# A change to a kernel

A Trainium2 kernel in raw Bass. Each change is traced through the code before it is run; then its result is given, and at the end why.

## The inputs

From the reference program:

~~~python
D_MODEL = 1024
BATCH = 1
SEQ = 1024
DEPTH = 1
CHUNK = 64
POOL_WIDTH = 512
POOL_WINDOWS = (2, 4, 8, 16)
POOL_GROUPS = len(POOL_WINDOWS)
POOL_GROUP_DIM = POOL_WIDTH // POOL_GROUPS
HEAD_DIM = 64
N_Q_HEADS = 8
N_KV_HEADS = 2
GQA_GROUP = N_Q_HEADS // N_KV_HEADS
WINDOW = 128
WINDOW_CHUNKS = WINDOW // CHUNK
ROPE_THETA = 500000.0
ROT_DIM = HEAD_DIM // 4
Q_WIDTH = N_Q_HEADS * HEAD_DIM
KV_WIDTH = N_KV_HEADS * HEAD_DIM
IN_WIDTH = POOL_WIDTH + Q_WIDTH + 2 * KV_WIDTH + 2 * D_MODEL
SPLITS = (POOL_WIDTH,
          POOL_WIDTH + Q_WIDTH,
          POOL_WIDTH + Q_WIDTH + KV_WIDTH,
          POOL_WIDTH + Q_WIDTH + 2 * KV_WIDTH,
          POOL_WIDTH + Q_WIDTH + 2 * KV_WIDTH + D_MODEL)
PEER_HEADS = 8
PEER_QDIM = 256
PEER_HALF = PEER_QDIM // 2
N_KEYS = 128
N_EXPERTS = N_KEYS * N_KEYS
PEER_TOPK = 16
PEER_BLOCK = 128
EPS = 1e-6
kernel_name = "chunk_causal_pool_swa_peer_hybrid"
_drawn_inputs = setup_inputs
def setup_inputs(seed: int = 0) -> dict:
    key = jax.random.key(seed)
    ks = jax.random.split(key, 17)
    f32 = jnp.float32
    n = lambda k, shape: jax.random.normal(k, shape, f32)
    return {
        "x": n(ks[0], (BATCH, SEQ, D_MODEL)),
        "g_mix": 1.0 + 0.02 * n(ks[1], (DEPTH, D_MODEL)),
        "w_in": n(ks[2], (DEPTH, D_MODEL, IN_WIDTH)) * D_MODEL ** -0.5,
        "w_pool_grp": n(ks[3], (DEPTH, POOL_GROUPS, POOL_GROUP_DIM, POOL_GROUP_DIM)) * POOL_GROUP_DIM ** -0.5,
        "pool_scale": 1.0 + 0.02 * n(ks[4], (DEPTH, POOL_WIDTH)),
        "attn_sinks": 0.5 * n(ks[5], (DEPTH, N_Q_HEADS)),
        "w_branch_pool": n(ks[6], (DEPTH, POOL_WIDTH, D_MODEL)) * POOL_WIDTH ** -0.5,
        "w_branch_attn": n(ks[7], (DEPTH, Q_WIDTH, D_MODEL)) * Q_WIDTH ** -0.5,
        "w_out": n(ks[8], (DEPTH, D_MODEL, D_MODEL)) * D_MODEL ** -0.5,
        "g_ffn": 1.0 + 0.02 * n(ks[9], (DEPTH, D_MODEL)),
        "w_peer_q": n(ks[10], (DEPTH, D_MODEL, PEER_HEADS * PEER_QDIM)) * D_MODEL ** -0.5,
        "peer_keys_1": n(ks[11], (DEPTH, N_KEYS, PEER_HALF)) * PEER_HALF ** -0.5,
        "peer_keys_2": n(ks[12], (DEPTH, N_KEYS, PEER_HALF)) * PEER_HALF ** -0.5,
        "expert_down": n(ks[13], (DEPTH, N_EXPERTS, D_MODEL)) * D_MODEL ** -0.5,
        "expert_up": n(ks[14], (DEPTH, N_EXPERTS, D_MODEL)) * PEER_HEADS ** -0.5,
        "g_final": 1.0 + 0.02 * n(ks[15], (D_MODEL,)),
    }
def setup_inputs(seed=0):
    import zlib
    import numpy as np
    out = dict(_drawn_inputs(seed))
    spreads = {}
    factors = {'g_mix': 2.83, 'pool_scale': 9.47, 'attn_sinks': 64.0, 'g_final': 23.536, 'g_ffn': 22.391}
    for name, (base, spread) in spreads.items():
        noise = np.random.default_rng([zlib.crc32(name.encode()), seed]).standard_normal(out[name].shape)
        drawn = base * np.exp(spread * noise) if base else spread * noise
        out[name] = __import__('jax').numpy.asarray(drawn.astype(out[name].dtype))
    for name, factor in factors.items():
        out[name] = (out[name] * factor).astype(out[name].dtype)
    return out
~~~

## The kernel

This version passes the check below. Parts that the changes do not touch are left out, as marked.

~~~python
from contextlib import ExitStack
import concourse.bass as bass
from concourse import mybir
import numpy as np
P = 128
D = 1024
KD = D // P
T = 1024
TG = 512
NG = T // TG
TT = TG // P
NBLK = T // P
# ... lines 13 to 17 left out
CH = 64
PH = 8
NK = 128
NPAIR = NK // 2
TOPK = 16
NSEL = PH * TOPK
EPS = 1e-6
DB = 3
ND = NBLK - DB
DT = ND * P
LEAD = (TT - DB) * P
DENSE = [*range(TT, NBLK), *range(DB, TT)]
SPLIT = ((0, 2), (2, ND))
# ... lines 31 to 33 left out
NBANK = 8
# ... lines 35 to 37 left out
U32 = mybir.dt.uint32
# ... lines 39 to 48 left out
C_IDENT = 0
C_PERM = C_IDENT + P
C_IOTA = C_PERM + P
NCONST = C_IOTA + P
# ... lines 53 to 58 left out
PRE = list(range(4, NPAIR, 10))
NPRE = 2 * len(PRE)
# ... lines 61 to 65 left out
FIRST_LATE = min(LATE.values())
# ... lines 67 to 110 left out
def bank_before():
    last, before = {}, {}
    for job, n in BANK_OF.items():
        before[job] = last.get(n)
        last[n] = job
    return before
BEFORE = bank_before()
NORMS = [(g, n) for g in range(NG) for n in range(2)]
ROOTS = {norm: ((0,), (1,), (2,), (3,)) for norm in NORMS}
ROOTS[0, 0] = ((0, 1), (2, 3))
ROOTS[1, 0] = ((0, 1, 2, 3),)
SCALES = {norm: ("dve", "dve", "act", "both") for norm in NORMS}
SCALES[0, 0] = ("dve", "pool", "act", "dve")
SCALES[1, 0] = ("act", "act", "act", "act")
def roots_until(g, n, t):
    before = sum(len(ROOTS[norm]) for norm in NORMS[:NORMS.index((g, n))])
    return before + [t in of for of in ROOTS[g, n]].index(True) + 1
def scales_until(engine, g, n, t):
    of = [who for norm in NORMS[:NORMS.index((g, n))] for who in SCALES[norm]] + list(SCALES[g, n][:t + 1])
# ... lines 130 to 132 left out
def mixer(nc, io, scr):
    with ExitStack() as ctx:
        room = (nc.sbuf_base + 31) // 32 * 32
        taken = [0]
        def place(name, shape, dt=F32, at=None):
            size = 4
            for n in shape[1:]:
                size *= n
            if at is None:
                at = taken[0]
                taken[0] += (size + 31) // 32 * 32
            return nc.alloc_sbuf_tensor_at(f"m_{name}", shape, dt, offset=room + at)
        def here():
            return taken[0]
        def sem(name):
            return ctx.enter_context(nc.semaphore(name))
        banks = [ctx.enter_context(nc.psum_tensor(f"bank{i}", [P, 512], F32)) for i in range(NBANK)]
        at_h = here()
        h = place("h", [P, ND, D])
        hlo = place("hlo", [P, ND, D], F32R, at_h)
        hT = place("hT", [P, KD, ND, P], F32R)
        end_h = room + here()
        const = place("const", [P, NCONST])
        sel_all = place("sel", [P, 2, ND, NSEL])
        gate_all = place("gate", [P, ND, NSEL])
        at_cols = here()
        end_choice = room + here()
        sel, gate = sel_all[:, :, 0:TT], gate_all[:, 0:TT]
# ... lines 161 to 182 left out
        zr = place("zr", [P, 2, TG])
        rot = place("rot", [P, 2, TG])
        yalo = place("yalo", [P, 4, TG], F32R, at_zr)
        at_q = here()
        q4 = place("q4", [P, 4, TG])
        mhi_of = [place("mhi0", [P, KD // 2, TG], F32R, at_q), place("mhi1", [P, KD // 2, TG], F32R, at_pT)]
# ... lines 189 to 194 stand in the diff
        vT_end = place("vT_end", [P, CH])
        v = place("v", [P, 2, TT, P], F32, at_h + 4 * TT * D)
        at_pr = here()
        pr = [place(f"pr{i}", [P, NH, P]) for i in range(2)]
        at_prT = here()
        prT = place("prT", [P, NH, P])
# ... lines 201 to 211 left out
        itop = place("itop", [P, 2, TT, TOPK], U32)
# ... lines 213 to 215 left out
        ctop_kept = place("ctop", [P, TT, TOPK], U32)
        cij = place("cij", [P, 2, TT, TOPK], U32)
        cijf_kept = place("cijf", [P, 2, TT, TOPK])
        spot = place("spot", [P, 2, TT, TOPK])
        gsm = place("gsm", [P, TT, PH])
        eidx = place("eidx", [P, TT, NSEL], I32)
        assert room + taken[0] <= nc.sbuf_usable_end, room + taken[0] - nc.sbuf_usable_end
        s12 = [place(f"s12_{i}", [P, 2, 2, TT, P], F32, at) for i, at in enumerate((at_pooled, at_yaT, at_sg, at_prT))]
        hits = [place(f"hits{i}", [P, TT * TOPK, TOPK], F32, at) for i, at in enumerate((at_sums, at_pr))]
        vlate = [place(f"vlate{i}", [P, TT, 2, TOPK], F32, at_gffn + 512 * i) for i in range(4)]
        ilate = [place(f"ilate{i}", [P, 2, TT, TOPK], U32, at_gffn + 2048 + 512 * i) for i in range(4)]
        hits_late = [hits[0], place("hits_late", [P, TT * TOPK, TOPK], F32, at_rope)]
        ident = const[:, C_IDENT:C_IDENT + P]
        temps = banks[TEMPS]
        first_now = temps[:, 0:TT * TOPK].rearrange("p (t k) -> p t k", t=TT)
        ctop_now = temps[:, 64:64 + TT * TOPK].bitcast(U32).rearrange("p (t k) -> p t k", t=TT)
        itop_now = temps[:, 128:128 + 2 * TT * TOPK].bitcast(U32).rearrange("p (i t k) -> p i t k", i=2, t=TT)
# ... lines 233 to 276 left out
        topk_done = sem("topk_done")
        hit_ready = sem("hit_ready")
        chosen = sem("chosen")
# ... lines 280 to 282 left out
        lead_in, lead_high, lead_low = sem("lead_in"), sem("lead_high"), sem("lead_low")
        pre_done, pre_kept = sem("pre_done"), sem("pre_kept")
        pre_out = [sem(f"pre_out{i}") for i in range(2)]
        last_chosen = sem("last_chosen")
        sel_turned, sel_kept = sem("sel_turned"), sem("sel_kept")
# ... lines 288 to 312 left out
        for m in range(KD):
            for i, name in enumerate(("gp", "ga")):
                frees[name, m] = (sig_ready, 2 * m + 1 + i, 2 * KD) if m > 1 else (early_kept, 2 * m + 1 + i, TT)
            frees["bp", m] = frees["ba", m] = (merged, m + 1, KD)
        for n in range(2 * PH):
            frees["pq", n] = (qd_ready, n + 1, 2 * PH)
# ... lines 319 to 324 stand in the diff
            return pr[t % 2][:, 4 * kv:4 * kv + 4]
        def scaled_place(g, n, t):
            return junk[t][:] if (g, n) == (1, 0) else h[:, t]
        def wait_scaled(eng, g, n, t):
            for engine, done in h_by.items():
# ... lines 330 to 332 left out
        def part_scaled(engine, g, n, t):
            who = SCALES[g, n][t]
            if who != "both":
                return slice(0, D)
            return slice(0, D // 2) if engine == "act" else slice(D // 2, D)
# ... lines 338 to 341 left out
        def wait_used(eng, n):
            g, i = divmod(n, NTILE)
            tile = TILES[i]
            if g == NG:
# ... lines 346 to 352 left out
        def _(sp):
# ... lines 354 to 356 left out
            def load_tile(n):
# ... lines 358 to 360 left out
                src = io["tiles"][i] if g < NG else io["downT"][2 * PRE[i // 2] + i % 2]
                sp.dma_start(raw[:, n % RING], src).then_inc(tile_in[n % RING], 16)
            load_x(0)
            for dst, src in ((const, io["const"]), (vecs, io["vecs"])):
                sp.dma_start(dst[:], src).then_inc(consts_in, 16)
# ... lines 366 to 369 left out
            for dst, src in ((wgrp, io["wgrp"]), (keys, io["keys"]), (gffn, io["gffn"])):
                sp.dma_start(dst[:], src).then_inc(late_in, 16)
            for g in range(NG):
                for i in range(NTILE):
# ... lines 374 to 383 left out
                    if i == TILE["pq", 6] and g + 1 == NG:
# ... lines 385 to 388 left out
                        sp.dma_start(x[:, 0], scr["h2T"]).then_inc(lead_in, 16)
                        sp.wait_ge(choice_out, 64)
                        sp.dma_start(sel_all[:, 0, TT], scr["sel1"][DB]).then_inc(lead_in, 16)
                        sp.dma_start(sel_all[:, 1, TT], scr["sel2"][DB]).then_inc(lead_in, 16)
                        sp.dma_start(gate_all[:, TT], scr["gate"][DB]).then_inc(lead_in, 16)
# ... lines 394 to 402 left out
            for i in range(NPRE):
                if NG * NTILE + RING + i < LAST:
                    load_tile(NG * NTILE + RING + i)
                sp.wait_ge(pre_kept, i + 1)
# ... lines 407 to 410 left out
            sp.wait_ge(lead_in, 64)
            for i in range(2):
                sp.wait_ge(pre_out[i], 8 * NPRE)
        @block.tensor
        def _(pe):
            pe.sem_inc(job_full, NJ)
            pe.wait_ge(consts_in, 16 * 2)
            for g in range(NG):
                def begin(*job):
                    before = BEFORE[job]
# ... lines 421 to 425 left out
                    if BANK_OF[job] == TEMPS and job[0] == "xo":
                        pe.wait_ge(pr_ready, (g + 1) * 2 * TT)
                        if g:
                            pe.wait_ge(hit_ready, 2 * g * PH)
# ... lines 430 to 513 left out
                for t in range(TT):
# ... lines 515 to 527 left out
                    for c in range(2):
                        of = slice(c * CH, (c + 1) * CH)
# ... lines 530 to 549 left out
                def out_term(k, t, n):
                    out = begin("xo", t, n) if k == 0 else bank("xo", t, n)
                    ts, ds = slice(t * P, (t + 1) * P), slice(n * 512, (n + 1) * 512)
# ... lines 553 to 562 left out
                for of, ks in (((0, 1), range(SPLIT_OUT, KD - 1)), ((0, 1), (KD - 1,)), ((2,), range(SPLIT_OUT, KD))):
                    weights("out", ks[-1])
                    for t in of:
# ... lines 566 to 578 left out
                def against_keys(n):
                    out = begin("ss", n)
                    pe.wait_ge(qd_ready, g * 2 * PH + n + 1)
                    for t in range(TT):
                        ins = nc.tensor.matmul(out[:, t * P:(t + 1) * P], qd[:, n % 4, t * P:(t + 1) * P],
                                               keys[:, n % 2], start=True, stop=True)
                    ins.then_inc(job_full, 1)
                project(("pq", 0), ("pq", 0), half=1)
                for n in range(2 * PH):
                    if n + 1 < 2 * PH:
                        project(("pq", n + 1), ("pq", n + 1))
# ... lines 590 to 595 stand in the diff
                pe.wait_ge(w_low, n + 1)
# ... lines 597 to 621 stand in the diff
            def tile_high(to):
                while made[0] < min(to, LAST):
                    n = made[0]
                    act.wait_ge(tile_in[n % RING], 16 * (n // RING + 1))
                    if n >= RING:
                        wait_used(act, n - RING)
                    nc.scalar.activation(whi[:, n % RING], raw[:, n % RING], ACT.Copy).then_inc(w_high, 1)
# ... lines 629 to 631 left out
            def root(g, n, of):
                act.wait_ge(var_ready, roots_until(g, n, of[0]))
                at = slice(of[0], of[-1] + 1)
                nc.scalar.activation(std[:, at], var[:, at], ACT.Sqrt).then_inc(std_ready, 1)
            def scaled(g, n, t):
                act.wait_ge(rinv_ready, roots_until(g, n, t))
                ds = part_scaled("act", g, n, t)
                nc.scalar.activation(scaled_place(g, n, t)[:, ds], x[:, t, ds], ACT.Copy,
                                     scale=rinv[:, t:t + 1]).then_inc(h_by["act"], 1)
            def sqrt_soon(of):
                nc.scalar.activation(small[:, 20:21], of, ACT.Sqrt, scale=0.0)
            def turned(g, n, ks=range(KD)):
                for k in ks:
# ... lines 645 to 647 left out
                    nc.scalar.activation(hT[:, k, 0:TT], by_tile(bank(*job)[:]), ACT.Copy, scale=gain).then_inc(hT_ready, 1)
                    if n and g == 0:
                        nc.scalar.activation(h32[:, k], bank(*job)[:, TG - LEAD:], ACT.Copy, scale=gain).then_inc(h32_ready, 1)
            def keep_raw(g, i, *job):
# ... lines 652 to 654 left out
                nc.scalar.activation(zr[:, i % 2], bank(*job)[:], ACT.Copy).then_inc(raw_ready, 1)
            def gates_exp(g):
                act.wait_ge(garg_ready, g + 1)
                nc.scalar.activation(gate[:], gate[:], ACT.Exp).then_inc(gexp_ready, 1)
# ... lines 659 to 672 left out
            nc.scalar.activation(mask[:], mask_in_f32[:], ACT.Copy).then_inc(mask_ready, 1)
            act.wait_ge(zeroed, 1)
            for g in range(NG):
# ... lines 676 to 678 left out
                for j in range(NPOOL):
# ... lines 680 to 682 left out
                    nc.scalar.activation(pT[:, j, PAD:], bank("p", j)[:], ACT.Copy).then_inc(p_ready, 1)
# ... lines 684 to 689 left out
                nc.scalar.activation(vT[:, 0:CH], vT_end[:], ACT.Copy).then_inc(vT_begun, 1)
                nc.scalar.activation(vT[:, CH:], bank("v")[:], ACT.Copy)
                act.wait_ge(vT_begun, g + 1)
                nc.scalar.activation(vT_end[:], bank("v")[:, TG - CH:], ACT.Copy).then_inc(vT_kept, 1)
                after("v")
                for j in range(4):
                    keep_raw(g, 1 + j, "q", j)
                    after("q", j)
                    if j == 0:
                        for c in range(2):
                            wait_job(act, g, "vT", c)
                            nc.scalar.activation(v[:, c].rearrange("p t c -> p (t c)"), bank("vT", c)[:], ACT.Copy).then_inc(v_ready, 1)
                def expon(t):
# ... lines 703 to 706 left out
                    if t == 0 and g:
                        act.wait_ge(chosen, FIRST_LATE)
# ... lines 709 to 711 left out
                    for hd in range(NH):
                        src = bank("sc", t, hd // 4)[:, hd % 4 * P:(hd % 4 + 1) * P]
                        nc.scalar.activation(pr_of(t, hd // 4)[:, hd % 4], src, ACT.Exp, bias=negm[:, hd:hd + 1], scale=HD ** -0.5,
                                             accum_out=rs[t % 2][:, hd:hd + 1]).then_inc(exp_ready, 1)
                def keep_early(t):
                    wait_job(act, g, *EARLY[t])
                    nc.scalar.activation(sg[:, t // 2, t % 2], bank(*EARLY[t])[:], ACT.Copy).then_inc(early_kept, 1)
# ... lines 719 to 723 left out
                for t in range(TT):
# ... lines 725 to 728 left out
                    nc.scalar.activation(yaT[:, :, t * P:(t + 1) * P],
                                         bank("pv", t)[:].rearrange("p (j c) -> p j c", j=4), ACT.Copy).then_inc(yaT_ready, 1)
# ... lines 731 to 734 left out
                def merge_high(m):
# ... lines 736 to 740 left out
                    nc.scalar.activation(mhi(m), sg[:, m % 2, 0], ACT.Copy).then_inc(m_high, 1)
                for m in range(KD):
                    for i, n in enumerate(("gp", "ga")):
                        src = sg[:, m, i] if m < 2 else bank(n, m)[:]
# ... lines 745 to 749 left out
                        nc.scalar.activation(sg[:, m % 2, i], src, ACT.Sigmoid).then_inc(sig_ready, 1)
# ... lines 751 to 773 left out
                def keep_q(n):
# ... lines 775 to 777 left out
                    nc.scalar.activation(qd[:, n % 4], bank("pq", n)[:], ACT.Copy).then_inc(qd_ready, 1)
                    after("pq", n)
                more = g + 1 < NG
                keep_q(0)
                for n in range(2 * PH):
                    if n + 1 < 2 * PH:
# ... lines 784 to 787 left out
                    nc.scalar.activation(s12[n // 4][:, n // 2 % 2, n % 2].rearrange("p t c -> p (t c)"), bank("ss", n)[:],
                                         ACT.Copy).then_inc(ss_ready, 1)
# ... lines 790 to 797 left out
                        for t in {12: (0, 1), 13: (2, 3)}.get(n, ()):
                            scaled(g + 1, 0, t)
                    if not more and n == 7:
                        act.wait_ge(lead_in, 64)
                        nc.scalar.activation(hT[:, :, TT], x[:, 0].rearrange("p (k n) -> p k n", k=KD),
# ... lines 803 to 810 stand in the diff
                    act.wait_ge(pre_out[i % 2], 16 * (i // 2))
                for half, (a, b) in enumerate(SPLIT):
# ... lines 813 to 823 stand in the diff
            def link(ins):
                own[0] += 1
                ins.then_inc(pool_own, 1)
                pool.wait_ge(pool_own, own[0])
            def tile_low(to):
                while made[0] < min(to, LAST):
                    n = made[0]
                    pool.wait_ge(w_high, n + 1)
                    nc.gpsimd.tensor_tensor(wlo[:, n % RING], raw[:, n % RING], whi[:, n % RING].bitcast(F32),
                                            ALU.subtract).then_inc(w_low, 1)
                    made[0] += 1
            def pool_mean(g, j):
                pool.wait_ge(p_ready, g * NPOOL + j + 1)
                src, lo = pT[:, j], 0
                for i in range(j + 1):
                    lo += 1 << i
                    dst = sums[:, i % 2]
                    link(nc.gpsimd.tensor_tensor(dst[:, lo:], src[:, lo:], src[:, lo - (1 << i):PAD + TG - (1 << i)], ALU.add))
                    src = dst
                head = src[:, PAD:2 * PAD]
                link(nc.gpsimd.tensor_tensor(head, head, rope[:, R_CNT + j * PAD:R_CNT + (j + 1) * PAD], ALU.mult))
                link(nc.gpsimd.tensor_scalar(src[:, PAD:], src[:, PAD:], 1.0 / (2 << j), None, ALU.mult))
                nc.gpsimd.tensor_tensor(pooled[:, j], src[:, PAD:], pT[:, j, PAD:], ALU.subtract).then_inc(pooled_ready, 1)
                pool.wait_ge(pooled_ready, g * NPOOL + j + 1)
            def choose(g, hd, i, between=None):
                cols = slice(hd * TOPK, (hd + 1) * TOPK)
                of = hits if g + 1 == NG or hd < FIRST_LATE else hits_late
                if (g, hd) == (NG - 1, PH - 1):
                    return
                pool.wait_ge(hit_ready, g * 2 * PH + 2 * hd + i + 1)
                hit = of[i][:].rearrange("p (t k) j -> p t k j", t=TT)
                link(nc.gpsimd.tensor_tensor(hit, hit, itopf[:, i].unsqueeze(2)
# ... lines 856 to 858 left out
                for n in (8, 4, 2, 1):
                    dst = hit[:, :, :, 0:n] if n > 1 else sel[:, i, :, cols].unsqueeze(3)
# ... lines 861 to 863 left out
                if g + 1 == NG:
                    pool.sem_inc(chosen, 1)
# ... lines 866 to 869 left out
                nc.gpsimd.tensor_copy(eidx[:, :, cols], scaled).then_inc(chosen, 1)
                pool.wait_ge(chosen, g * PH + hd + 1)
            def keep_choice(g):
                pool.wait_ge(topk_done, g + 1)
                of = slice(g * TT, (g + 1) * TT)
                for name, src in (("sel1", sel[:, 0]), ("sel2", sel[:, 1]), ("eidx", eidx[:]), ("gate", gate[:])):
                    if name != "eidx" or g + 1 < NG:
                        pool.dma_start(scr[name][of].rearrange("t p n -> p t n"), src).then_inc(choice_out, 16)
# ... lines 878 to 882 left out
            for g in range(NG):
# ... lines 884 to 920 left out
                if g + 1 == NG:
                    for hd in range(PH):
                        choose(g, hd, 0)
                        tile_low(made[0] + 1)
                        if hd == 2:
                            pool.wait_ge(lead_high, 1)
                            nc.gpsimd.tensor_tensor(*(v.rearrange("p (k n) -> p k n", k=KD) for v in (hlo[:, TT], x[:, 0])),
                                                    hT[:, :, TT].bitcast(F32), ALU.subtract).then_inc(lead_low, 1)
# ... lines 929 to 942 left out
        def _(dve):
            own = [0]
            def link(ins):
                own[0] += 1
                ins.then_inc(dve_own, 1)
                dve.wait_ge(dve_own, own[0])
# ... lines 949 to 953 left out
            def norm_start(g, n, of):
                dve.wait_ge(ssq_ready, roots_until(g, n, of[0]))
                at = slice(of[0], of[-1] + 1)
                nc.vector.tensor_scalar(var[:, at], ssq[:, at], 1.0 / D, EPS, ALU.mult, ALU.add).then_inc(var_ready, 1)
            def norm_end(g, n, of):
                dve.wait_ge(std_ready, roots_until(g, n, of[0]))
# ... lines 960 to 969 left out
            def turned_low(g, n, k):
# ... lines 971 to 975 left out
                nc.vector.scalar_tensor_tensor(out=hlo[:, 0:TT, k * P:(k + 1) * P], in0=by_tile(bank(*job)[:]), scalar=gain,
                                               in1=hT[:, k, 0:TT].bitcast(F32), op0=ALU.mult, op1=ALU.subtract).then_inc(hT_low, 1)
# ... lines 978 to 997 left out
            def top_pairs(g, hd, values, places, to, low_parts=None, firsts=None):
# ... lines 999 to 1004 left out
                cols = slice(hd * TOPK, (hd + 1) * TOPK)
# ... lines 1006 to 1037 left out
                iota = const[:, C_IOTA:C_IOTA + TOPK]
# ... lines 1039 to 1043 left out
            def last_choice(i):
                hit = hits[i][:].rearrange("p (t k) j -> p t k j", t=TT)
                dve.wait_ge(hit_ready, (NG * PH - 1) * 2 + i + 1)
                link(nc.vector.tensor_tensor(hit, hit, itopf[:, i].unsqueeze(2).to_broadcast([P, TT, TOPK, TOPK]), ALU.mult))
                nc.vector.tensor_reduce(sel[:, i, :, (PH - 1) * TOPK:], hit, AX.X, ALU.add).then_inc(last_chosen, 1)
            def gates_start():
                by_head = gate[:].rearrange("p t (h k) -> p t h k", h=PH)
                link(nc.vector.tensor_copy(gsm[:], by_head[:, :, :, 0]))
                nc.vector.tensor_tensor(by_head, by_head, gsm[:].unsqueeze(3).to_broadcast([P, TT, PH, TOPK]),
                                        ALU.subtract).then_inc(garg_ready, 1)
            def gates_end(g):
# ... lines 1055 to 1058 left out
                nc.vector.tensor_tensor(by_head, by_head, gsm[:].unsqueeze(3).to_broadcast([P, TT, PH, TOPK]),
                                        ALU.mult).then_inc(topk_done, 1)
                dve.wait_ge(topk_done, g + 1)
# ... lines 1062 to 1070 left out
            for g in range(NG):
# ... lines 1072 to 1077 left out
                for i in range(5):
# ... lines 1079 to 1083 left out
                    nc.vector.tensor_tensor(to, rot[:, 0], rot[:, 1], ALU.add).then_inc(roped, 1)
                    dve.wait_ge(roped, g * 5 + i + 1)
                sink = vecs[:, V_SINK:V_SINK + NH]
                def maxima(t):
# ... lines 1088 to 1096 left out
                    nc.vector.tensor_tensor(sarg, sink, mx, ALU.subtract).then_inc(m_ready, 1)
                    dve.wait_ge(m_ready, g * TT + t + 1)
                def ya_low(t):
                    dve.wait_ge(yaT_ready, g * TT + t + 1)
                    ts = slice(t * P, (t + 1) * P)
                    nc.vector.tensor_tensor(yalo[:, :, ts], bank("pv", t)[:].rearrange("p (j c) -> p j c", j=4),
                                            yaT[:, :, ts].bitcast(F32), ALU.subtract).then_inc(yaT_low, 1)
                def shares(t):
                    dve.wait_ge(exp_ready, g * 9 * TT + 9 * t + 1)
                    link(nc.vector.tensor_copy(es_now, es[t % 2]))
                    for kv in range(2):
                        of = slice(4 * kv, 4 * kv + 4)
# ... lines 1109 to 1117 left out
                for t in range(TT):
# ... lines 1119 to 1125 left out
                    nc.vector.scalar_tensor_tensor(out=yplo[:, t], in0=bank("grp", t)[:],
                                                   scalar=vecs[:, V_PSCALE + t:V_PSCALE + t + 1],
                                                   in1=ypT[:, t].bitcast(F32), op0=ALU.mult, op1=ALU.subtract).then_inc(yp_low, 1)
# ... lines 1129 to 1131 left out
                def merge_low(m):
                    dve.wait_ge(m_high, g * KD + m + 1)
                    nc.vector.tensor_tensor(mlo[:, m], sg[:, m % 2, 0], mhi(m).bitcast(F32), ALU.subtract).then_inc(m_low, 1)
                for m in range(KD):
# ... lines 1136 to 1140 left out
                    nc.vector.tensor_tensor(sg[:, m % 2, 0], sg[:, m % 2, 0], sg[:, m % 2, 1], ALU.add).then_inc(merged, 1)
# ... lines 1142 to 1162 left out
                def add_mixed(t):
                    for n in range(2):
                        wait_job(dve, g, "xo", t, n)
                        part = x[:, t, n * 512:(n + 1) * 512]
                        nc.vector.tensor_tensor(part, part, bank("xo", t, n)[:], ALU.add).then_inc(x2_ready, 1)
# ... lines 1168 to 1192 left out
                for hd in range(PH):
# ... lines 1194 to 1196 left out
                        top_keys(g, hd, vlate[hd - FIRST_LATE], ilate[hd - FIRST_LATE])
                    else:
                        last = more and hd == FIRST_LATE - 1
                        firsts, places = (None, itop) if last else (first_now, itop_now)
                        top_keys(g, hd, vtop, places, firsts)
                        if more and hd == 2:
# ... lines 1203 to 1213 stand in the diff
SOON = 8
# ... lines 1215 to 1220 stand in the diff
def of_vector(u):
    return (u + 1) // QV
# ... lines 1223 to 1240 stand in the diff
        banks = [ctx.enter_context(nc.psum_tensor(f"tbank{i}", [P, 512], F32)) for i in range(ROH)]
        tiota = ctx.enter_context(nc.psum_tensor("tiota", [P, 512], F32))
# ... lines 1243 to 1250 stand in the diff
        quad_done, quad_kept = sem("quad_done"), sem("quad_kept")
        block = ctx.enter_context(nc.Block())
        @block.sync
        def _(sp):
            late["first_loads"](sp)
            for c in range(NTC):
                sp.wait_ge(quad_kept, QUADS * (c + 1))
                dst = scr["table"][:, :, c].rearrange("q p n -> p q n")
                src = out[:, c % 2].rearrange("p q e t -> p q (e t)")
                if c == NTC - 1:
                    sp.dma_start(dst[:, 0:SOON], src[:, 0:SOON]).then_inc(first_out, 16)
                    dst, src = dst[:, SOON:], src[:, SOON:]
                sp.dma_start(dst, src).then_inc(chunk_out[c % 2], 16)
        @block.tensor
        def _(pe):
            for u in range(NQUAD):
# ... lines 1267 to 1271 left out
                if u >= ROH:
                    pe.wait_ge(quad_kept, u - ROH + 1)
                for t in range(4):
                    ins = nc.tensor.matmul(banks[u % ROH][:, t * P:(t + 1) * P], hot[:, u % ROH, 1, t],
                                           hot[:, u % ROH, 0, t], start=True, stop=True)
# ... lines 1277 to 1283 stand in the diff
                    act.wait_ge(chunk_out[c % 2], 16 * (c // 2))
                if u + SPLIT_AHEAD == NQUAD:
                    act.wait_ge(late["tdown_in"][0], 16)
                    nc.scalar.activation(late["tdown_hi"][:, 0], late["tdown"][:, 0], ACT.Copy).then_inc(late["down_high"], 1)
                act.wait_ge(quad_done, u + 1)
                nc.scalar.activation(out[:, c % 2].rearrange("p q e t -> p (q e) t")[:, :, t:t + 4],
                                     banks[u % ROH][:].rearrange("p (t i) -> p i t", t=4), ACT.Copy).then_inc(quad_kept, 1)
        @block.vector
        def _(dve):
            split = [0]
            def link(ins):
# ... lines 1295 to 1312 stand in the diff
                    dve.wait_ge(first_by_pool, of_pool(QG * (s - 1) - 1))
                    dve.wait_ge(first_by_vector, of_vector(QG * (s - 1) - 1))
                link(nc.vector.tensor_tensor(low_raw, iota[:, 0:LOWS].unsqueeze(1).to_broadcast([P, TQ, LOWS]),
                                             digits[:, 1, ts].unsqueeze(2).to_broadcast([P, TQ, LOWS]), ALU.is_equal))
                nc.vector.tensor_tensor(low_hot[:, s % 2], low_raw, cols[:, 1, ts].unsqueeze(2).to_broadcast([P, TQ, LOWS]),
                                        ALU.mult).then_inc(low_ready, 1)
                nc.vector.tensor_tensor(turns(high_hot[:, s % 2])[:, :, 0:TV - 4], highs.to_broadcast([P, QG // QV, TV - 4, HIGHS]),
# ... lines 1320 to 1332 stand in the diff
                    dve.wait_ge(quad_done, u - ROH + 1)
                of = cols[:, 2, 4 * u:4 * u + 4]
                nc.vector.tensor_tensor(hot[:, u % ROH, 1], iota.unsqueeze(1).to_broadcast([P, 4, P]),
                                        of.unsqueeze(2).to_broadcast([P, 4, P]), ALU.is_equal).then_inc(second_ready, 1)
                if by_vector(u):
                    dve.wait_ge(low_ready, s + 1)
                    dve.wait_ge(high_ready, 2 * s + 2)
                    nc.vector.tensor_tensor(hot[:, u % ROH, 0].rearrange("p t (a b) -> p t a b", b=LOWS),
                                            thigh[:, s % 2, u % QG // QV].unsqueeze(3).to_broadcast([P, 4, HIGHS, LOWS]),
                                            low_hot[:, s % 2, t:t + 4].unsqueeze(2).to_broadcast([P, 4, HIGHS, LOWS]),
                                            ALU.mult).then_inc(first_by_vector, 1)
        @block.gpsimd
        def _(pool):
            for u in range(NQUAD):
                s, t = u // QG, u % QG * 4
# ... lines 1348 to 1351 left out
                if u >= ROH:
                    pool.wait_ge(quad_done, u - ROH + 1)
                nc.gpsimd.tensor_tensor(hot[:, u % ROH, 0].rearrange("p t (a b) -> p t a b", b=LOWS),
                                        low_hot[:, s % 2, t:t + 4].unsqueeze(2).to_broadcast([P, 4, HIGHS, LOWS]),
                                        high_hot[:, s % 2, t:t + 4].unsqueeze(3).to_broadcast([P, 4, HIGHS, LOWS]),
                                        ALU.mult).then_inc(first_by_pool, 1)
            pool.wait_ge(first_by_pool, of_pool(NQUAD - 1))
            pool.wait_ge(late["down_high"], 1)
            nc.gpsimd.tensor_tensor(late["tdown_lo"][:, 0], late["tdown"][:, 0], late["tdown_hi"][:, 0].bitcast(F32),
                                    ALU.subtract).then_inc(late["down_low"], 1)
RU = 8
# ... lines 1363 to 1377 left out
def places_of_experts(nc, io, scr, kept, ctx):
    taken = [kept["end_h"]]
    def sb(name, shape, dt=F32):
        at = taken[0]
        size = 4
# ... lines 1383 to 1386 left out
        return nc.alloc_sbuf_tensor_at(name, shape, dt, offset=at)
    def sem(name):
        return ctx.enter_context(nc.semaphore(name))
    late = {}
# ... lines 1391 to 1395 left out
        late[name] = [sb(f"{name}0", shape, dt)]
# ... lines 1397 to 1408 left out
        late[name] = sb(f"e_{name}", shape, dt)
# ... lines 1410 to 1414 left out
    def first_loads(sp):
# ... lines 1416 to 1420 left out
        sp.dma_start(late["gate"][:], scr["gate"][0:DB].rearrange("t p n -> p t n")).then_inc(late["gate_in"], 16)
# ... lines 1422 to 1429 left out
def halves(p, q, half=1):
    return 2 * (2 * p + q) + half + 1
def experts(nc, io, scr, kept, late):
# ... lines 1433 to 1439 left out
    with ExitStack() as ctx:
        def sem(name):
            return ctx.enter_context(nc.semaphore(name))
# ... lines 1443 to 1630 left out
        def _(act):
# ... lines 1632 to 1645 left out
            def expert_gelu(p, q, half):
                cols = slice(SPLIT[half][0] * P, SPLIT[half][1] * P)
                src, dst = down_out(half), weight_place(p, q, half)
                if p in PRE:
# ... lines 1650 to 1652 left out
                    src = w[:, q, cols]
# ... lines 1654 to 1656 left out
            def weights_high(p, q, half):
                cols = slice(SPLIT[half][0] * P, SPLIT[half][1] * P)
# ... lines 1659 to 1734 left out
        def _(dve):
            link_count = [0]
            def link(ins):
                link_count[0] += 1
                ins.then_inc(norm_own, 1)
                dve.wait_ge(norm_own, link_count[0])
            def row(n):
                kind, b, k = ROWS[n]
                dve.wait_ge(up_in[n % RU], 16 * (n // RU + 1))
                src = up[:, n % RU]
# ... lines 1745 to 1757 left out
                else:
                    dve.wait_ge(row_used, n)
                    ins = nc.vector.scalar_tensor_tensor(out=acc[:], in0=src, scalar=act_of[:, b, k:k + 1], in1=acc[:],
# ... lines 1761 to 1809 left out
            def weights_rest(p, q, half):
                cols = slice(SPLIT[half][0] * P, SPLIT[half][1] * P)
# ... lines 1812 to 1884 left out
def build(nc, io):
    scr = {n: nc.dram_tensor(f"all_{n}", shape, dt, kind="Internal").ap() for n, shape, dt in (
# ... lines 1887 to 1889 left out
    kept = mixer(nc, io, scr)
    with ExitStack() as ctx:
        late = places_of_experts(nc, io, scr, kept, ctx)
# ... lines 1893 to 1908 left out
    rot, half = HD // 4, HD // 8
# ... lines 1910 to 1945 left out
def kernel(**inputs):
# ... lines 1947 to 1950 left out
    io = {n: nc.dram_tensor(f"in_{n}", a.shape, F32, kind="ExternalInput").ap() for n, a in arrays.items()}
    io["out"] = nc.dram_tensor("out", (NBLK, P, D), F32, kind="ExternalOutput").ap()
# ... lines 1953 to 1955 left out
~~~

## The check

Each version is built for the chip and then run in the instruction-level simulator with its race detector on. The run must end, and the outputs must be finite and agree with the reference within bounds. A version can fail by a data race, a semaphore race, a deadlock, NaN or inf, wrong values, a read of memory that it has not written, or a refusal by the build. The simulator fills memory that was never written with NaN and refuses most reads of bytes that still belong to an earlier tile.

## Change 1, to the kernel above

~~~diff
--- before.py
+++ after.py
@@ -189,6 +189,7 @@
         junk = [place(f"junk{i}", [P, D], F32, at) for i, at in enumerate((at_q, at_q + 4 * D, at_zr, at_zr + 4 * D))]
         carry = place("carry", [P, NPOOL, PAD])
         cols = place("cols", [P, 3, DT], F32, at_cols)
+        digits = place("digits", [P, 2, DT], F32, at_cols + 4 * 3 * DT)
         pre = place("pre", [P, 2, DT], F32, at_q)
         kT = place("kT", [P, CH + TG])
         vT = place("vT", [P, CH + TG], F32, at_q + 4 * (3 * TG - CH))
@@ -319,6 +320,8 @@
             frees["ss", n] = (ss_ready, n + 1, 2 * PH)
         def bank(*job):
             return banks[BANK_OF[job]]
+        def turned_to(of):
+            return ((banks[0], banks[1]), (banks[6], banks[1][:, P:]), (banks[2], banks[3]))[of]
         def temps_used(g):
             return 2 * (g * PH + (FIRST_LATE - 1 if g + 1 < NG else PH))
         def pr_of(t, kv):
@@ -590,6 +593,11 @@
                     against_keys(n)
                 pe.wait_ge(ss_ready, g * 2 * PH + 2 * PH)
                 pe.wait_ge(qd_ready, g * 2 * PH + 2 * PH)
+            def turn_cols(of, src):
+                for t in range(ND):
+                    ins = nc.tensor.transpose(turned_to(of)[t // 4][:, t % 4 * P:(t % 4 + 1) * P], src[:, t], ident)
+                    if t in (3, ND - 1):
+                        ins.then_inc(sel_turned, 1)
             pe.wait_ge(lead_low, 1)
             for i in range(NPRE):
                 n = NG * NTILE + i
@@ -597,25 +605,24 @@
                 if i >= PRE_BANKS // 2:
                     pe.wait_ge(pre_kept, i - PRE_BANKS // 2 + 1)
                 for half, (a, b) in enumerate(SPLIT):
+                    if half and i == NPRE - 1:
+                        pe.wait_ge(lead_in, 64)
+                        pe.wait_ge(pre_kept, NPRE - 2)
+                        pe.wait_ge(chosen, NG * PH - 1)
+                        pe.wait_ge(last_chosen, 1)
+                        turn_cols(0, sel_all[:, 0])
                     out = banks[2 * i % PRE_BANKS + half][:, 0:(b - a) * P].rearrange("p (t c) -> p t c", c=P)
                     for k in range(KD):
                         at = slice(k * P, (k + 1) * P)
                         ins = term(out, whi[:, n % RING, at], wlo[:, n % RING, at], hT[:, k, a:b], hlo[:, a:b, at],
                                    k == 0, k == KD - 1)
                 ins.then_inc(pre_done, 1)
-            pe.wait_ge(lead_in, 64)
-            pe.wait_ge(pre_kept, NPRE)
-            pe.wait_ge(chosen, NG * PH - 1)
-            pe.wait_ge(last_chosen, 1)
-            for n in range(3 * ND):
-                if n == ND:
-                    pe.wait_ge(topk_done, NG)
-                if n == 2 * ND:
-                    pe.wait_ge(last_chosen, 2)
-                src = (sel_all[:, 0], gate_all[:], sel_all[:, 1])[n // ND][:, n % ND]
-                ins = nc.tensor.transpose(banks[n // 4][:, n % 4 * P:(n % 4 + 1) * P], src, ident)
-                if n % 4 == 3 or n + 1 == 3 * ND:
-                    ins.then_inc(sel_turned, 1)
+            pe.wait_ge(pre_kept, NPRE - 1)
+            pe.wait_ge(last_chosen, 2)
+            turn_cols(2, sel_all[:, 1])
+            pe.wait_ge(sel_kept, 2)
+            pe.wait_ge(topk_done, NG)
+            turn_cols(1, gate_all[:])
         @block.scalar
         def _(act):
             made = [0]
@@ -803,8 +810,14 @@
                                              ACT.Copy).then_inc(lead_high, 1)
                 if more:
                     turned(g + 1, 0)
+            def keep_cols(of, before):
+                for i, size in enumerate((4 * P, DT - 4 * P)):
+                    act.wait_ge(sel_turned, before + i + 1)
+                    nc.scalar.activation(cols[:, of, i * 4 * P:i * 4 * P + size], turned_to(of)[i][:, 0:size],
+                                         ACT.Copy).then_inc(sel_kept, 1)
             for i in range(NPRE):
                 if i == NPRE - 1:
+                    keep_cols(0, 0)
                     gates_exp(NG - 1)
                 act.wait_ge(pre_done, i + 1)
                 if i >= 2:
@@ -813,11 +826,10 @@
                     ins = nc.scalar.activation(pre[:, i % 2, a * P:b * P], banks[2 * i % PRE_BANKS + half][:, 0:(b - a) * P], ACT.Copy)
                 ins.then_inc(pre_kept, 1)
                 tile_high(NG * NTILE + i + RING + 1)
-            flat = cols[:].rearrange("p i n -> p (i n)")
-            for n in range(0, 3 * DT, 512):
-                act.wait_ge(sel_turned, n // 512 + 1)
-                size = min(512, 3 * DT - n)
-                nc.scalar.activation(flat[:, n:n + size], banks[n // 512][:, 0:size], ACT.Copy).then_inc(sel_kept, 1)
+            keep_cols(2, 2)
+            act.wait_ge(pre_kept, NPRE)
+            nc.scalar.activation(banks[ROH][:, 0:P], const[:, C_IOTA:C_IOTA + P], ACT.Copy)
+            keep_cols(1, 4)
         @block.gpsimd
         def _(pool):
             own, made = [0], [0]
@@ -1203,11 +1215,15 @@
                             dve.wait_ge(h2_ready, DB)
                             norm_end(g + 1, 0, range(TT))
                         top_pairs(g, hd, vtop, places, hits, g + 1 if last else None, firsts)
+            last_choice(0)
             gates_start()
-            last_choice(0)
+            last_choice(1)
             gates_end(NG - 1)
-            last_choice(1)
-    return {"const": const, "cols": cols, "at_hot": end_choice + 4 * 3 * DT, "gate": gate_all, "hT": hT, "hlo": hlo, "end_h": end_h, "end_choice": end_choice}
+            dve.wait_ge(sel_kept, 2)
+            link(nc.vector.tensor_scalar(digits[:, 1], cols[:, 0], 0.5 - LOWS / 2, TO_LOWS, ALU.add, ALU.add))
+            link(nc.vector.tensor_scalar(digits[:, 0], digits[:, 1], TO_LOWS, None, ALU.subtract))
+            nc.vector.tensor_tensor(digits[:, 1], cols[:, 0], digits[:, 0], ALU.subtract)
+    return {"const": const, "cols": cols, "digits": digits, "at_hot": end_choice + 4 * 5 * DT, "gate": gate_all, "hT": hT, "hlo": hlo, "end_h": end_h, "end_choice": end_choice}
 TC = 64
 NTC = DT // TC
 QUADS = TC // 4
@@ -1215,6 +1231,8 @@
 SPLIT_AHEAD = 16
 HIGHS, LOWS = 16, 8
 QG, QV = 10, 5
+ROH = 4
+TO_LOWS = LOWS * 1.5 * 2.0 ** 23
 TQ, TV = 4 * QG, 4 * QV
 def by_vector(u):
     return u % QV == QV - 1
@@ -1223,18 +1241,14 @@
 def of_pool(u):
     return u + 1 - of_vector(u)
 def gate_table(nc, io, scr, kept, late):
-    ROH = 4
     NQUAD = NTC * QUADS
-    const, cols = kept["const"], kept["cols"]
+    cols, digits = kept["cols"], kept["digits"]
     chunk_out, first_out = late["chunk_out"], late["first_out"]
     with ExitStack() as ctx:
         def sem(name):
             return ctx.enter_context(nc.semaphore(name))
         hot = nc.alloc_sbuf_tensor_at("hot", [P, ROH, 2, 4, P], F32, offset=kept["at_hot"])
-        at_digits = kept["at_hot"] + ROH * 2 * 4 * P * 4
-        digits = nc.alloc_sbuf_tensor_at("digits", [P, 2, DT], F32, offset=at_digits)
-        assert at_digits + 2 * DT * 4 <= late["split_at"] and NQUAD % QG == 0
-        whole = nc.alloc_sbuf_tensor_at("whole", [P, DT], U32, offset=late["free_at"])
+        assert kept["at_hot"] + ROH * 2 * 4 * P * 4 <= late["split_at"] and NQUAD % QG == 0
         high_hot = nc.alloc_sbuf_tensor_at("high_hot", [P, 2, TQ, HIGHS], F32, offset=late["free_at"] + 4 * D)
         low_hot = nc.alloc_sbuf_tensor_at("low_hot", [P, 2, TQ, LOWS], F32, offset=late["free_at"] + 4 * D + 4 * 2 * TQ * HIGHS)
         out = nc.alloc_sbuf_tensor_at("t_out", [P, 2, NPAIR, 2, TC], F32, offset=late["out_at"])
@@ -1243,8 +1257,7 @@
         iota = tiota[:, 0:P]
         low_raw = tiota[:, P:P + TQ * LOWS].rearrange("p (t b) -> p t b", b=LOWS)
         thigh = ctx.enter_context(nc.psum_tensor("thigh", [P, 2, QG // QV, 4, HIGHS], F32))
-        iota_ready = sem("t_iota_ready")
-        digits_ready, split_ready = sem("digits_ready"), sem("split_ready")
+        split_ready = sem("split_ready")
         low_ready, high_ready = sem("low_ready"), sem("high_ready")
         first_by_pool, first_by_vector = sem("first_by_pool"), sem("first_by_vector")
         second_ready = sem("second_ready")
@@ -1277,7 +1290,6 @@
                 ins.then_inc(quad_done, 1)
         @block.scalar
         def _(act):
-            nc.scalar.activation(iota, const[:, C_IOTA:C_IOTA + P], ACT.Copy).then_inc(iota_ready, 1)
             for u in range(NQUAD):
                 c, t = u // QUADS, u % QUADS * 4
                 if t == 0 and c >= 2:
@@ -1295,18 +1307,12 @@
                 split[0] += 1
                 ins.then_inc(split_ready, 1)
                 dve.wait_ge(split_ready, split[0])
-            def digits_of(at):
-                link(nc.vector.tensor_copy(whole[:, at], cols[:, 0, at]))
-                link(nc.vector.tensor_scalar(whole[:, at], whole[:, at], LOWS - 1, None, ALU.bitwise_and))
-                link(nc.vector.tensor_copy(digits[:, 1, at], whole[:, at]))
-                nc.vector.tensor_tensor(digits[:, 0, at], cols[:, 0, at], digits[:, 1, at], ALU.subtract).then_inc(digits_ready, 1)
             def hots_of_digits(s):
                 def turns(ap):
                     return ap.rearrange("p (h t) a -> p h t a", t=TV)
                 ts = slice(s * TQ, (s + 1) * TQ)
                 highs = iota[:, 0:P:LOWS].unsqueeze(1).unsqueeze(1)
                 of = turns(digits[:, 0, ts].unsqueeze(2).to_broadcast([P, TQ, HIGHS]))
-                dve.wait_ge(digits_ready, 2 if s else 1)
                 if s:
                     dve.wait_ge(low_ready, s)
                 if s >= 2:
@@ -1320,13 +1326,9 @@
                                         of[:, :, 0:TV - 4], ALU.is_equal).then_inc(high_ready, 1)
                 nc.vector.tensor_tensor(thigh[:, s % 2], highs.to_broadcast([P, QG // QV, 4, HIGHS]),
                                         of[:, :, TV - 4:], ALU.is_equal).then_inc(high_ready, 1)
-            dve.wait_ge(iota_ready, 1)
-            digits_of(slice(0, TQ))
             hots_of_digits(0)
             for u in range(NQUAD):
                 s, t = u // QG, u % QG * 4
-                if u == 2:
-                    digits_of(slice(TQ, DT))
                 if u % QG == QG // 2 and s + 1 < NQUAD // QG:
                     hots_of_digits(s + 1)
                 if u >= ROH:
~~~

### Trace

1. The diff, hunk by hunk.
- `digits` is placed in `mixer` at `at_cols + 4 * 3 * DT`, shape [P, 2, DT].
- `turned_to(of)` gives PSUM targets: of 0 uses banks 0 and 1, of 1 uses bank 6 and `banks[1][:, P:]`, of 2 uses banks 2 and 3.
- `turn_cols` issues ND transposes and increments `sel_turned` twice.
- PE: `turn_cols(0)` moves inside the last pre job, followed by of 2 and then of 1, with new waits on `pre_kept` and `sel_kept`.
- ACT: `keep_cols` copies banks into `cols` and increments `sel_kept`; `keep_cols(0, 0)` is called at i = NPRE - 1.
- ACT tail: `keep_cols(2, 2)`, an iota copy into `banks[ROH]`, then `keep_cols(1, 4)`.
- DVE tail: `last_choice` and the gate steps are reordered, `digits` is computed, and `at_hot` grows by 2·DT words.
- `ROH` and `TO_LOWS` become globals.
- `gate_table` loses its own `digits`, `whole`, `iota_ready`, `digits_ready`, the iota copy and `digits_of`.

2. Numbers. TT = 4, NBLK = 8, ND = 5, DT = 640. `range(4, 64, 10)` has 6 entries, so NPRE = 12. The value of `PRE_BANKS` is in left-out lines. Job i writes banks `2 * i % PRE_BANKS + half`. With PRE_BANKS = 8, jobs 8, 9, 10 and 11 use banks 0/1, 2/3, 4/5 and 6/7. The new waits match that map: `pre_kept, NPRE - 2` before banks 0 and 1, `NPRE - 1` before banks 2 and 3.

3. Bank reuse on PE, taking that map. `turn_cols(0)` writes bank 0 for t = 0 to 3 and bank 1 columns 0:128 for t = 4. `pre_kept >= 10` covers jobs 0 to 9, so job 8's copies are complete. `turn_cols(2)` writes banks 2 and 3 after `pre_kept >= 11`, which also covers job 9. ACT reads these banks only after `act.wait_ge(sel_turned, before + i + 1)`. Counts: of 0 gives 1 and 2, of 2 gives 3 and 4, of 1 gives 5 and 6, matching `before` = 0, 2, 4.

4. Does `turn_cols(1)` reach bank 6 too early? Job 11, half 0, writes bank 6 and ACT copies it to `pre`, ending in `pre_kept` = 12. PE's waits before `turn_cols(1)` are `pre_kept >= 11`, `last_chosen >= 2`, `sel_kept >= 2` and `topk_done >= NG`. ACT's order at the end is `keep_cols(0, 0)` (`sel_kept` 1, 2), `gates_exp`, `pre_done >= 12`, the copies of job 11 (`pre_kept` 12), then `keep_cols(2, 2)` (`sel_kept` 3, 4). So `sel_kept >= 2` is met before job 11's copies are issued. `topk_done` comes from `gates_end`, whose waits are left out; `gexp_ready` is incremented before job 11's copies as well. No printed wait puts ACT's read of bank 6 before PE's transposes into bank 6. If PRE_BANKS is 8 this is an unordered write after read, and a same-bank conflict; the Trainium skill's "PSUM — Partial Sum Buffer" states that two engines on one bank and quadrant at once raise a collision error. If PRE_BANKS is 6, job 11 uses `22 % 6` = 4 and 5, job 10 uses 2 and 3, job 9 uses 0 and 1.

5. Correction of the map in step 2. With PRE_BANKS = 6 the waits fit exactly: banks 0 and 1 are last used by job 9, freed at `pre_kept` = 10 = NPRE - 2; banks 2 and 3 by job 10, freed at 11 = NPRE - 1; bank 4 = `banks[ROH]` by job 11, freed at 12, which is the `act.wait_ge(pre_kept, NPRE)` before the iota copy. This fit is tighter than for 8, and DVE uses `banks[TEMPS]` for top-k during the pre jobs, so at least one bank is outside the ring. The map with 6 is the likelier one. Then bank 6 is no pre bank and step 4's suspicion falls. Whether bank 6 is TEMPS is left out; `topk_done >= NG` follows DVE's last `top_pairs` in either case.

6. Bank 1 in `turn_cols(1)`. t = 4 writes `banks[1][:, P:][:, 0:128]`, columns 128:256. ACT's read of columns 0:128 increments `sel_kept` to 2, and `pe.wait_ge(sel_kept, 2)` closes it.

7. Deadlock check. PE in job 11 waits `pre_kept >= 10`, `chosen`, `last_chosen >= 1`. ACT produces `pre_kept` 10 and 11 in trips 9 and 10, before `keep_cols(0, 0)`. `last_choice(0)` needs only `hit_ready`. DVE then runs `gates_start`, `last_choice(1)`, `gates_end`, which needs `gates_exp`, behind `keep_cols(0, 0)`, behind `turn_cols(0)`. No cycle forms. `dve.wait_ge(sel_kept, 2)` is met by then.

8. Who else holds the bytes of `cols` when `keep_cols(0, 0)` now writes them? `cols` starts at `at_cols`, an overlay on tensors placed in left-out lines. `cols[:, 0]` is bytes 0 to 2560, written after `sel_turned >= 1`, hence after `last_chosen >= 1`. `digits` is bytes 7680 to 12800 of the same region, written after `gates_end`. The tenants of these bytes are in left-out lines. `pre` lives at `at_q`, and the store of `pre` to DRAM is still pending then; its distance from `at_cols` cannot be formed.

9. The digit arithmetic. TO_LOWS = 8·1.5·2^23 = 1.5·2^26, where the fp32 spacing is 8. For integer c in 0 to 127, c - 3.5 + TO_LOWS rounds to the nearest multiple of 8. c = 0 gives -3.5, rounding to 0; c = 7 gives 3.5, rounding to 0; c = 8 gives 4.5, rounding to 8; c = 127 gives 123.5, rounding to 120. No ties occur. `digits[:, 0]` is 8·floor(c/8) and `digits[:, 1]` is c mod 8, as before. The result of the first instruction is stored in fp32, so the rounding happens. The two `link` calls order the three instructions; the third writes `digits[:, 1]` after the second has completed.

10. Crossing into `gate_table`. The last `digits` write and the iota copy carry no increment, and `digits_ready` and `iota_ready` are gone. The `cols` copies in the old code also crossed the block boundary with no wait on `sel_kept` in the printed `gate_table` lines; the boundary's behaviour is not printed, so this order rests on it.

11. The moved iota write. `gate_table` reads `iota = tiota[:, 0:P]`, where `tiota` is a fresh `nc.psum_tensor("tiota", ...)` allocated after four `tbank` tensors. The only writer of `tiota[:, 0:P]` was the removed activation. The new copy writes `banks[ROH][:, 0:P]`, the tensor `bank4` of `mixer`, released when that `ExitStack` closes. The address may coincide with physical bank 4, but under the name `tiota` nothing writes columns 0:128. The first read is in `hots_of_digits(0)`: `iota[:, 0:LOWS]` in the `is_equal` that writes `low_raw`. Those bytes belong to the earlier tensor `bank4`, and the simulator refuses most reads of bytes that still belong to an earlier tile. By contrast `digits` and `cols` are passed on as the same handles, so their reads are under the writer's name.

12. Forecast. The read of `tiota` in step 11 happens on every schedule and ranks first among certain faults. The bank 6 race of step 4 would come earlier but needs PRE_BANKS = 8, which step 5 makes unlikely; the overlay in step 8 is only possible. The version is expected to stop at the first DVE instruction of `gate_table`, on a read of PSUM still holding `bank4`'s data.

Verdict before the run: it reads memory that it has not written, or goes out of bounds (chance of passing: 30 in 100).

### Result

The version read memory that it had not written, or went out of bounds.

~~~text
RuntimeError: Attempt to read data for psum tensor tiota (id: 13) accessed memory that's potentially conflicting with
  - bank4 (line 149, 
~~~

## Trying a fix

Step 11 found this fault: `tiota` (id 13) is the fresh PSUM tensor of `gate_table`, `bank4` the mixer's tensor that `banks[ROH]` names at ROH = 4. The message is cut after "line 149". The repair writes the iota through `tiota` again, with a semaphore before DVE's first read.

~~~diff
--- before.py
+++ after.py
@@ -828,6 +828,4 @@
                 tile_high(NG * NTILE + i + RING + 1)
             keep_cols(2, 2)
-            act.wait_ge(pre_kept, NPRE)
-            nc.scalar.activation(banks[ROH][:, 0:P], const[:, C_IOTA:C_IOTA + P], ACT.Copy)
             keep_cols(1, 4)
         @block.gpsimd
@@ -1243,5 +1241,5 @@
 def gate_table(nc, io, scr, kept, late):
     NQUAD = NTC * QUADS
-    cols, digits = kept["cols"], kept["digits"]
+    const, cols, digits = kept["const"], kept["cols"], kept["digits"]
     chunk_out, first_out = late["chunk_out"], late["first_out"]
     with ExitStack() as ctx:
@@ -1258,5 +1256,5 @@
         low_raw = tiota[:, P:P + TQ * LOWS].rearrange("p (t b) -> p t b", b=LOWS)
         thigh = ctx.enter_context(nc.psum_tensor("thigh", [P, 2, QG // QV, 4, HIGHS], F32))
-        split_ready = sem("split_ready")
+        iota_ready, split_ready = sem("t_iota_ready"), sem("split_ready")
         low_ready, high_ready = sem("low_ready"), sem("high_ready")
         first_by_pool, first_by_vector = sem("first_by_pool"), sem("first_by_vector")
@@ -1291,4 +1289,5 @@
         @block.scalar
         def _(act):
+            nc.scalar.activation(iota, const[:, C_IOTA:C_IOTA + P], ACT.Copy).then_inc(iota_ready, 1)
             for u in range(NQUAD):
                 c, t = u // QUADS, u % QUADS * 4
@@ -1327,4 +1326,5 @@
                 nc.vector.tensor_tensor(thigh[:, s % 2], highs.to_broadcast([P, QG // QV, 4, HIGHS]),
                                         of[:, :, TV - 4:], ALU.is_equal).then_inc(high_ready, 1)
+            dve.wait_ge(iota_ready, 1)
             hots_of_digits(0)
             for u in range(NQUAD):
~~~

ACT fills columns 0:128 of `tiota` and DVE waits for count 1 before its first read, as in the version that passed. The early transposes and the digits in `mixer` stay. One semaphore returns, and ACT waits for nothing before its increment, so no cycle arises. The remaining risk is a hidden second fault: `digits` is written last without an increment and crosses the block boundary, and its overlay rests on left-out lines. Chance of passing: 82 in 100.

The patched version passed the check.

The run confirms that `tiota[:, 0:P]` lacked a writer under its own name; the patched version was not run on a chip. The patch cures this by restoring the copy, `iota_ready` and DVE's wait. It gives up the iota prepared in `mixer`, with the `act.wait_ge(pre_kept, NPRE)` before it. That this wait can go agrees with the run, though no run tested its removal alone.

## Why change 1 failed

The deciding rule comes from the check and the message: the simulator refuses most reads, through a new tensor, of bytes that still belong to an earlier tensor. Before the change, the copy in `gate_table` wrote through `tiota`, and `dve.wait_ge(iota_ready, 1)` ordered the read behind it. The refused read is likely the `is_equal` on `iota[:, 0:LOWS]` in `hots_of_digits(0)`; the message names no instruction.

The Trainium skill's "PSUM — Partial Sum Buffer" states that PSUM data persist until overwritten. If the two one-bank tensors coincide, as is likely, a chip would probably find the iota in place (not run).

The trace in hindsight. Step 11 decided it. The message agrees with its "may coincide": it names `bank4` as potentially conflicting with `tiota`.

Steps 2 to 5 guessed `PRE_BANKS`; step 5 replaced 8 by 6. Step 2's sentence that the new waits match the map of 8 was too strong: there jobs 8 and 9 would free their banks at counts 9 and 10, one below each wait. Steps 8 and 10 rested on left-out lines and the unprinted block boundary. The patched version keeps `turn_cols(1, gate_all[:])` with the same waits on PE, the same `digits` overlay and the same crossing of `digits` without `digits_ready`, and the simulator reported none of them, so the bank 6 race of step 4 did not appear there. That pass also agrees with the arithmetic of step 9. The iota's crossing, which step 10 also names, is gone from it. On the chip these are not run.

To carry over. When a change moves a write into an earlier block whose tensors are released, check that the later reader uses the handle that was written and not a newly allocated tensor that merely lands on the same bytes, unless something writes them through the new tensor first.
